# A change to a kernel

A Trainium2 kernel in raw Bass. Each change is traced through the code before it is run; then its result is given, and at the end why.

## The inputs

From the reference program:

~~~python
D_MODEL = 1024
BATCH = 1
SEQ = 512
DEPTH = 1
MEM_LEN = 256
CONV_W = 512
CONV_WIDTH = 3
ATT_HEADS = 8
ATT_DH = 64
ATT_W = ATT_HEADS * ATT_DH
MOBA_BLOCK = 256
MOBA_TOPK = 3
Q_CHUNK = 16
MEM_HEADS = 4
MEM_DH = 128
MEM_W = MEM_HEADS * MEM_DH
NUM_BUCKETS = 32
MAX_EXACT = NUM_BUCKETS // 2
MAX_DISTANCE = 1024
D_FF = 2816
FFN_CONV_WIDTH = 3
N_BRANCHES = 3
RMS_EPS = 1e-6
NEG = -1e30
IN_SPLITS = [CONV_W, CONV_W, CONV_W, ATT_W, ATT_W, ATT_W, MEM_W, D_MODEL, D_MODEL, D_MODEL]
IN_COLS = sum(IN_SPLITS)
IN_OFFSETS = list(np.cumsum(IN_SPLITS)[:-1])
HG_HEADS = 4
HG_DK = 128
HG_DV = 128
HG_WIDTH = HG_HEADS * HG_DV
SA_HEADS = 4
SA_DH = 64
SA_WIDTH = SA_HEADS * SA_DH
MEM_DH_2 = 64
MEM_WIDTH = MEM_HEADS * MEM_DH_2
MIX_WIDTH = HG_WIDTH + SA_WIDTH + MEM_WIDTH
IDX_HEADS = 8
IDX_DH = 64
TOPK_MAX = 256
N_MEM = 256
D_FF_2 = -(-8 * D_MODEL // (3 * 256)) * 256
CHUNK = 64
Q_BLOCK = 128
EPS = 1e-6
IN_WIDTH = sum(IN_SIZES)
f32 = jnp.float32
def setup_inputs(seed=0):
    out = dict(first_inputs(seed))
    for name, value in second_inputs(seed + 1).items():
        if name != "x":
            out[name + "_2"] = value
    return out
def setup_inputs(seed=0):
    import zlib
    import numpy as np
    out = dict(_drawn_inputs(seed))
    spreads = {}
    factors = {'g_mem': 7.573,
     'b_gate': 8.0,
     'ffn_conv_b': 5.857,
     'norm_mix_2': 6.531,
     'norm_mem_2': 41.967,
     'norm_ffn_2': 16.492,
     'hg_out_gain_2': 21.643,
     'sa_q_gain_2': 141.559,
     'sa_k_gain_2': 97.483,
     'mem_q_gain_2': 37.76,
     'mem_k_gain_2': 46.289}
    for name, (base, spread) in spreads.items():
        noise = np.random.default_rng([zlib.crc32(name.encode()), seed]).standard_normal(out[name].shape)
        drawn = base * np.exp(spread * noise) if base else spread * noise
        out[name] = __import__('jax').numpy.asarray(drawn.astype(out[name].dtype))
    for name, factor in factors.items():
        out[name] = (out[name] * factor).astype(out[name].dtype)
    return out
~~~

## The kernel

This version passes the check below. Parts that the changes do not touch are left out, as marked.

~~~python
import math
from contextlib import ExitStack
import numpy as np
import concourse.bass as bass
from concourse import mybir
F32 = mybir.dt.float32
F32R = mybir.dt.float32r
U8 = mybir.dt.uint8
ACT = mybir.ActivationFunctionType
ALU = mybir.AluOpType
AX = mybir.AxisListType
P = 128
# ... lines 13 to 18 left out
SLOT = 2048
COLS = SLOT // KT
DFF = 2816
FT = DFF // P
HEADS, DH = 8, 64
MHEADS, MDH = 4, 128
NB, NB_EXACT, NB_DIST = 32, 16, 1024
HG, HDK = 4, 128
SAH = 4
# ... lines 28 to 33 left out
VEC = {}
# ... lines 35 to 42 left out
LOADS = [("mem_kv", 4), ("qm", 2), ("v", 2), ("q", 2), ("k", 2), ("cc", 2), ("cv", 2), ("cb", 2),
         ("branch", 18), ("w_out", 4), ("mem_k2", 1), ("up", 22), ("down", 12), ("mem_v2", 1),
         ("iq", 2), ("idx", 1),
         ("hf", 2), ("hq", 2), ("sq", 1), ("sk", 1), ("mq", 1), ("sv", 1), ("hi", 2), ("hg", 2),
         ("w_out_2", 4), ("up_2", 22), ("down_2", 12)]
FIRST = {}
_at = 0
for _name, _n in LOADS:
    FIRST[_name] = _at
    _at += _n
NLOADS = _at
# ... lines 54 to 61 left out
TAIL = 18
NORM_HG = TAIL + 10
NLP = 4
PIECES = (0, 2, 4, KT)
LAG = 3
MEM_PRODUCTS = [72 * s // (MHEADS * TT + LAG + 1) for s in range(MHEADS * TT + LAG + 2)]
# ... lines 68 to 73 stand in the diff
CONV_AHEAD, CONV_BEHIND = 5, 4
CONV_PRODUCTS = [CONV_AHEAD + (12 * KT - CONV_AHEAD - CONV_BEHIND) * s // (HEADS * TT + LAG)
                 for s in range(HEADS * TT + LAG + 1)] + [12 * KT]
CONV_TILE = [min(s for s in range(len(CONV_PRODUCTS)) if CONV_PRODUCTS[s] >= KT * (t + 1)) for t in range(12)]
CONV_STEPS = CONV_TILE[1:10:2]
LOWS = [("mem", KT), ("x", KT), ("turn_mem", 4), ("turn_att", 4), ("conv", 4), ("merged", KT), ("mem_k2", KT),
# ... lines 80 to 90 left out
PLACE, PREVIOUS = [], []
for _m in range(NLOADS):
    _alternate = [_n for _n in range(_m) if _n not in OWN_PLACE]
    if _m in OWN_PLACE:
        PLACE.append(OWN_PLACE[_m][0])
        PREVIOUS.append(OWN_PLACE[_m][1])
    else:
        PLACE.append(len(_alternate) % 2)
        PREVIOUS.append(_alternate[-2] if len(_alternate) > 1 else None)
class Slot:
    def __init__(self, bank, before, ready, load, per=0, ready_per=0):
        self.bank, self.before, self.ready, self.load = bank, before, ready, load
        self.per, self.ready_per = per, ready_per
def plan_banks():
    used, told = [0] * 8, [0] * 8
    slot = {}
    def use(key, bank, load=None):
        if load is None:
            told[bank] += 1
        slot[key] = Slot(bank, used[bank], told[bank] if load is None else load + 1, load)
        used[bank] += 1
    def tiles(name, n, banks=(0, 1, 2, 3), first=None, per=1):
        for t in range(n):
            last = first is not None and t % per == per - 1
            use((name, t), banks[t % len(banks)], first + t // per if last else None)
# ... lines 116 to 118 left out
    def loop(name, banks, times, ends, loads):
        own = [b for c, b in enumerate(banks) if c not in ends]
        for c, b in enumerate(banks):
            if c in ends:
                slot[name, c] = Slot(b, used[b] + banks[:c].count(b), ends[c] + 1, ends[c], banks.count(b), loads)
            else:
                earlier = [x for e, x in enumerate(banks[:c]) if e not in ends].count(b)
# ... lines 126 to 143 left out
    tiles("mem_k", 4, first=0, per=2)
    use(("spread", "mem"), 6)
    tiles("mem_v", 4, (4, 5, 7, 6), first=2, per=2)
    tiles("qm", 4, first=FIRST["qm"], per=2)
# ... lines 148 to 150 left out
    tiles("v", 8, (2, 3), first=FIRST["v"], per=4)
# ... lines 152 to 155 left out
    tiles("k", 4, first=FIRST["k"], per=2)
    attention("att", HEADS * TT)
    tiles("cc", 4, (2, 3), first=FIRST["cc"], per=2)
    tiles("cv", 4, (2, 3), first=FIRST["cv"], per=2)
    tiles("cb", 4, (2, 3), first=FIRST["cb"], per=2)
    tiles("turn_att", 4)
    loop("branch", [0, 1, 2, 3, 4, 5, 6, 7] * 2, 3,
         {c: FIRST["branch"] + m for m, c in enumerate((1, 3, 7, 9, 11, 15))}, 6)
    tiles("w_out", KT, first=FIRST["w_out"], per=2)
# ... lines 165 to 168 left out
    tiles("up_second", 4, first=FIRST["up"] + 2, per=2)
# ... lines 170 to 172 left out
    tiles("mem_v2", 2, first=FIRST["mem_v2"], per=2)
    together("iq", FIRST["iq"])
    norm("x_2")
    use(("ik", 0), 6, FIRST["idx"])
    use(("iw", 0), 1)
    for w in range(len(IDX)):
        use(("idx", w), 4 + w % 4)
    tiles("turn_km", 2, (2, 3))
    tiles("hf", 4, first=FIRST["hf"], per=2)
    tiles("hq", 4, first=FIRST["hq"], per=2)
    for t in range(16):
        use((LEVEL_LOADS[t // 4], t % 4), t % 3, FIRST["sq"] + t // 4 if t % 4 == 3 else None)
# ... lines 185 to 187 left out
    for lv in range(LEVELS):
        tiles(("level", lv), 2, (4 + 2 * (lv % 2), 5 + 2 * (lv % 2)))
    attention("mem_2", 2 * SAH * TT)
    tiles("hi", 8, (2, 3), first=FIRST["hi"], per=4)
    tiles("hg", 8, (2, 3), first=FIRST["hg"], per=4)
# ... lines 193 to 196 left out
    tiles("w_out_2", KT, (4, 5, 0, 1), first=FIRST["w_out_2"], per=2)
# ... lines 198 to 202 left out
class Chain:
    def __init__(self, engine, sem):
        self.engine, self.sem, self.n, self.add = engine, sem, 0, 0
    def __call__(self, ins):
        ins.then_inc(self.sem, 1)
        self.n += 1
        self.engine.wait_ge(self.sem, self.n + self.add)
    def enter(self, i, per):
        self.start, self.per, self.add = self.n, per, i * per
    def leave(self, times):
        assert self.n - self.start == self.per, (self.n - self.start, self.per)
        self.n += self.per * (times - 1)
        self.add = 0
def build(nc, A, out):
    slot = plan_banks()
    ctx = ExitStack()
    with ctx:
# ... lines 220 to 226 left out
        raw = [at(f"raw{s}", (48 + 8 * s) * K, [SLOT]) for s in range(2)]
        w_hi = [at(f"w_hi{s}", (64 + 8 * s) * K, [SLOT], F32R) for s in range(2)]
        w_lo = [at(f"w_lo{s}", (80 + 8 * s) * K, [SLOT], F32R) for s in range(2)]
# ... lines 230 to 242 left out
        for s, own_at in enumerate((40, 56, 44, 0)):
            w_hi.append(at(f"w_hi_own{s}", AR + own_at * K, [SLOT], F32R))
            w_lo.append(at(f"w_lo_own{s}", AR + (own_at + 8) * K, [SLOT], F32R))
# ... lines 246 to 272 left out
        part = [at(f"part{s}", AR + (88 + 2 * s) * K, [S]) for s in range(2)]
# ... lines 274 to 317 left out
        row_2 = [at(f"row_2{s}", AR + (72 + 2 * s) * K, [S]) for s in range(NLP)]
        pT_2 = [at(f"pT_2{s}", AR + (46 + 50 * s) * K, [TT, P]) for s in range(2)]
        assert base + AR + 98 * K <= nc.sbuf_usable_end, (base, AR, nc.sbuf_usable_end)
        bank = [ctx.enter_context(nc.psum_tensor(f"bank{b}", [P, 512], F32)) for b in range(8)]
        def sem(name):
            return ctx.enter_context(nc.semaphore(name))
# ... lines 324 to 329 stand in the diff
        lead_in = [sem(f"lead_in{c}") for c in range(3)]
        hi_piece, lo_piece = sem("hi_piece"), sem("lo_piece")
        mem_tok_in, x_tok_in, tok_sums, mean_ready = (sem(x_) for x_ in ("mem_tok_in", "x_tok_in", "tok_sums",
                                                                         "mean_ready"))
        x_in = [sem("x_in0"), sem("x_in1")]
        vec_in, const_in, onehot_in = (sem(x_) for x_ in ("vec_in", "const_in", "onehot_in"))
# ... lines 336 to 376 left out
        def turn(key, i=None):
            return slot[key].before if i is None else slot[key].before + slot[key].per * i
        def completion(key, i=None):
            s_ = slot[key]
            value = s_.ready if i is None else s_.ready + s_.ready_per * i
            return (bank_ready[s_.bank] if s_.load is None else w_used), value
        def scores(w):
            unit, _, _, keys = UNITS[w]
            return slice(w % 2 * M, (w % 2 + 1) * M) if unit == "mem_2" else slice(0, keys)
        def values(w, width):
            return slice(w % 2 * width, (w % 2 + 1) * width) if w >= UNIT0["att"] else slice(0, width)
        def B(key):
            return bank[slot[key].bank]
        @block.sync
        def _(sp):
            def load(n):
                sp.dma_start(raw[n % 2][:, :], A["weights"][n, :, :]).then_inc(raw_full[n % 2], 16)
            def stream(first, last):
                if first % 2:
                    sp.wait_ge(lo_ready, first - 1)
                    load(first)
                    first += 1
                turns = (last - first) // 2
                with sp.Fori(0, turns) as i:
                    for c in range(2):
                        sp.wait_ge(lo_ready, first + c - 1 + 2 * i)
                        sp.dma_start(raw[c][:, :], A["weights"][bass.ds(first + c + 2 * i, 1), :, :]
                                     .rearrange("n p c -> p (n c)")).then_inc(raw_full[c], 16)
                if (last - first) % 2:
                    sp.wait_ge(lo_ready, last - 2)
                    load(last - 1)
            def toeplitz(pair):
                if pair >= 2:
                    sp.wait_ge(neg_max, UNIT0["att"] + 2 * TT * (pair - 1))
                src = A["bias_scratch"]
                for j in range(2):
                    sp.dma_start(toep[pair % 2][:, j, :],
                                 bass.AP(src.tensor, (2 * pair + j) * 1024, [[1, P], [1, 896]])
                                 ).then_inc(toep_in[pair % 2], 16)
            def lead_piece(c):
                piece = slice(PIECES[c], PIECES[c + 1])
                sp.dma_start(lead[:, piece, :, :], A["lead"][:, piece, :, :]).then_inc(lead_in[c], 16)
            def x_half(c):
                half = slice(c * KT // 2, (c + 1) * KT // 2)
                sp.dma_start(x[:, half, :], A["xT"][:, half, :]).then_inc(x_in[c], 16)
            sp.dma_start(vec[:, :], A["vec"]).then_inc(vec_in, 16)
            for c in range(3):
                lead_piece(c)
            load(1)
            load(2)
            sp.dma_start(mem_tok[:, :, :], A["mem_tok"].rearrange("(t p) d -> p t d", p=P)).then_inc(mem_tok_in, 16)
            sp.dma_start(ident[:, :], A["ident"]).then_inc(const_in, 16)
            sp.dma_start(onehot[0:NB + 1, :], A["onehot"]).then_inc(onehot_in, 16)
            sp.dma_start(relb[0:NB, :], A["rel_bias"]).then_inc(onehot_in, 16)
            x_half(0)
            sp.wait_ge(lo_ready, 2)
            load(3)
            x_half(1)
            sp.wait_ge(lo_ready, 3)
            load(4)
            sp.dma_start(x_tok[:, :, :], A["x_tok"].rearrange("(t p) d -> p t d", p=P)).then_inc(x_tok_in, 16)
            stream(5, FIRST["v"] + 2)
            sp.wait_ge(bank_free[slot["bias", 1].bank], turn(("bias", 1)) + 1)
            sp.dma_start(A["bias_scratch"], bias_row[0:HEADS, :]).then_inc(bias_saved, 16)
            sp.wait_ge(bias_saved, 16)
            toeplitz(0)
            toeplitz(1)
            stream(FIRST["v"] + 2, FIRST["cb"])
            toeplitz(2)
            stream(FIRST["cb"], FIRST["branch"])
            toeplitz(3)
            stream(FIRST["branch"], FIRST["w_out"] + 2)
            sp.wait_ge(w_used, FIRST["w_out"])
            sp.dma_start(mem2T[:, :, :], A["mem2T"][:, :, :]).then_inc(mem2_in, 16)
            stream(FIRST["w_out"] + 2, FIRST["down"] + 2)
            sp.wait_ge(w_used, FIRST["down"])
            sp.dma_start(mem2T[:, :, :], A["mem2T"][:, :, :]).then_inc(mem2_in, 16)
            stream(FIRST["down"] + 2, FIRST["idx"] + 1)
            sp.wait_ge(w_used, FIRST["mem_v2"])
            sp.dma_start(masks[:, :, :], A["masks"]).then_inc(mask_in, 16)
            sp.dma_start(causal[:, :], A["causal"]).then_inc(mask_in, 16)
            stream(FIRST["idx"] + 1, NLOADS)
            for j in range(KT):
                sp.wait_ge(bank_free[j % 4], turn(("down_2", j % 4), j // 4) + 1)
                sp.dma_start(out.rearrange("(k p) t -> k p t", p=P)[j, :, :], x[:, j, :]).then_inc(stored, 16)
            sp.wait_ge(stored, 16 * KT)
        @block.gpsimd
        def _(pool):
            nc.gpsimd.memset(ones[:, :], 1.0).then_inc(set_up, 1)
            pool.wait_ge(set_up, 1)
# ... lines 467 to 475 left out
            for u_ in (1, 3):
                last = ("O", UNIT0["mem_2"] - u_)
                pool.wait_ge(bank_free[slot[last].bank], turn(last) + 1)
# ... lines 479 to 493 left out
            nc.gpsimd.memset(skT[0][64:P, :, :], 0.0).then_inc(padded, 1)
            pool.wait_ge(padded, 5)
            pool.wait_ge(*completion(("turn_km", 1)))
            nc.gpsimd.memset(kmT[1][0:64, :, :], 0.0).then_inc(padded, 1)
            pool.wait_ge(padded, 6)
# ... lines 499 to 504 stand in the diff
            n = {"sq": 0, "heads": 0, "x": 0}
            def ready(key, i=None):
                act.wait_ge(*completion(key, i))
            def frees(key, ins):
                ins.then_inc(bank_free[slot[key].bank], 1)
            def round_w(m, i=None, per=0):
                if i is None:
                    if m >= NLOADS:
                        return
                    act.wait_ge(raw_full[m % 2], 16 * (m // 2 + m % 2))
                    if PREVIOUS[m] is not None:
                        act.wait_ge(w_used, PREVIOUS[m] + 1)
                else:
# ... lines 518 to 523 stand in the diff
                nc.scalar.activation(square[n["sq"] % 2][:, 0:src.shape[-1]], src, ACT.Square).then_inc(squared, 1)
                n["sq"] += 1
            def root(width, sem_in, value):
                act.wait_ge(sem_in, value)
                nc.scalar.activation(st[:, 1, 0:width], st[:, 0, 0:width], ACT.Sqrt).then_inc(root_ready, 1)
            def norm_root(name, tokens):
                root(tokens // P, bank_free[7], turn(("sum", name)) + 1)
            def raised(hi, src, gain, j):
                nc.scalar.activation(hi, src, ACT.Copy, scale=vcol(gain, j)).then_inc(rounded, 1)
            def keep_rms(name, dst, tokens=S):
                ready(("spread", name))
                frees(("spread", name), nc.scalar.activation(dst[:, 0:tokens], B(("spread", name))[:, 0:tokens],
                                                             ACT.Copy))
            def tokens_out(name, dst, first=0, count=TT):
                for t in range(first, first + count):
                    ready((name, t))
                    frees((name, t), nc.scalar.activation(dst(t), B((name, t))[:, 0:COLS], ACT.Copy,
                                                          scale=st[:, 5, t % TT:t % TT + 1]))
            def turned(name, tiles, dst, scale=1.0):
                for j in tiles:
                    ready((name, j))
                    nc.scalar.activation(dst(j), B((name, j))[:, :], ACT.Copy, scale=scale).then_inc(rounded, 1)
            def attention(kind, count, between=None):
                rb, tb = (row, pT) if kind in ("mem", "att") else (row_2, pT_2)
                for s in range(count + LAG):
                    if s >= LAG:
# ... lines 550 to 554 left out
                        frees(("T", w), nc.scalar.activation(
                            tb[w % 2][:, 0:keys // P, :], B(("T", w))[:, 0:keys].rearrange("p (c t) -> p c t", t=P),
                            ACT.Copy))
                    if s < count:
# ... lines 559 to 569 left out
                        scale = MDH ** -0.5 if kind == "mem" else 1.0
                        if kind == "mem_2":
                            scale = q_root[:, int(unit == "mem_2"), 0, SAH * i + h:SAH * i + h + 1]
                        nc.scalar.activation(rb[w % NLP][:, 0:keys], src, ACT.Exp, bias=mx[:, w % 8, 1:2], scale=scale,
                                             accum_out=mx[:, w % 8, 2:3]).then_inc(exp_ready, 1)
                    if between is not None:
# ... lines 576 to 586 left out
            for c in range(3):
                act.wait_ge(lead_in[c], 16)
                piece = slice(PIECES[c], PIECES[c + 1])
                nc.scalar.activation(w_hi[0][:, :].rearrange("p (k c) -> p k c", k=KT)[:, piece, :], lead[:, piece, 1, :],
                                     ACT.Copy).then_inc(hi_ready if c == 2 else hi_piece, 1)
# ... lines 592 to 599 left out
            for half_ in range(2):
                cut = slice(half_ * SLOT // 2, (half_ + 1) * SLOT // 2)
                nc.scalar.activation(w_hi[1][:, cut], raw[1][:, cut], ACT.Copy).then_inc(hi_ready if half_ else hi_piece, 1)
# ... lines 603 to 618 left out
            for m in range(2):
                for t in (2 * m, 2 * m + 1):
                    ready(("mem_v", t))
                    frees(("mem_v", t), nc.scalar.activation(mv[:, t % 2, m * COLS:(m + 1) * COLS],
                                                             B(("mem_v", t))[:, 0:COLS], ACT.Copy,
                                                             scale=st[:, 5, 8 + t % 2:9 + t % 2]))
# ... lines 625 to 628 left out
            for t in range(2):
                ready(("bias", t))
                frees(("bias", t), nc.scalar.activation(bias_row[0:HEADS, t * 512:(t + 1) * 512],
                                                        B(("bias", t))[0:HEADS, :], ACT.Copy))
# ... lines 633 to 652 left out
            for t in range(4):
                wait_own(("cb", t))
                nc.scalar.activation(br_hi[:, t, :], cy[:, t, :], ACT.Copy).then_inc(rounded, 1)
            def merged_hi(j):
                act.wait_ge(merge_add, 4 + 16 + j + 1)
                nc.scalar.activation(br_hi[:, j, :], merged[:, j, :], ACT.Copy).then_inc(rounded, 1)
# ... lines 659 to 707 left out
            def up_turn(name, it, i=None):
                for m in range(2):
# ... lines 710 to 713 left out
                    for c in (2 * m, 2 * m + 1):
# ... lines 715 to 719 left out
                        nc.scalar.activation(y[c][:, :], tap[c % 2][:, :], ACT.Identity,
                                             bias=vec[:, bass.ds(j + VEC["ffn_conv_b"], 1)],
                                             scale=vec[:, bass.ds(j + (VEC["ffn_conv_w"] + 2 * 2 * FT), 1)]
# ... lines 723 to 727 left out
                for c in range(2):
                    act.wait_ge(prod, 2 * it + (c + 1))
                    nc.scalar.activation(a_hi[:, bass.ds(1024 * it + 512 * c, 512)], y[2 + c][:, :], ACT.Copy
# ... lines 731 to 736 left out
            for g in range(4):
# ... lines 738 to 746 left out
                for j in (2 * g, 2 * g + 1):
                    ready(("down", j % 4), j // 4)
                    squares(B(("down", j % 4))[:, :])
                    frees(("down", j % 4), nc.scalar.activation(down[:, j * S:(j + 1) * S], B(("down", j % 4))[:, :],
                                                                ACT.Copy))
            norm_root("down", S + M)
            round_w(FIRST["idx"])
            act.wait_ge(rms_col, 3)
            def memory_out(key, t, bank_cols, dst, last):
                ready(key)
                ins = nc.scalar.activation(dst[:, t, :], B(key)[:, bank_cols], ACT.Copy,
                                           scale=st[:, 5, 10 + t:11 + t])
                if last:
                    frees(key, ins)
            for t in range(MT):
                memory_out(("mem_k2", 0), t, slice(t * M, (t + 1) * M), km_tok, t == MT - 1)
            for j in range(2):
                next_input("norm_mix_2", j)
            for t in range(MT):
                memory_out(("mem_v2", t), t, slice(0, M), vm, True)
# ... lines 767 to 774 left out
            nc.scalar.activation(iwT[64:64 + IDXH, :], B(("ik", 0))[64:64 + IDXH, :], ACT.Copy).then_inc(iw_rows, 1)
# ... lines 776 to 780 left out
            for t in range(TT):
                ins = nc.scalar.activation(iw[:, t, :], B(("iw", 0))[:, t * IDXH:(t + 1) * IDXH], ACT.Copy,
                                           scale=st[:, 5, 4 + t:5 + t])
            frees(("iw", 0), ins)
            for w, (i, h) in enumerate(IDX):
                ready(("idx", w))
# ... lines 787 to 789 left out
                frees(("idx", w), nc.scalar.activation(relu[w % 2][:, 0:keys], B(("idx", w))[:, 0:keys], ACT.Relu))
            def turned_heads(name, dst, gain):
                for f in range(2):
                    ready((name, f))
                    if name == "turn_sk":
                        nc.scalar.activation(dst[0][0:64, f, :], B((name, f))[0:64, :], ACT.Copy,
                                             scale=vcol(gain, 0)[0:64, :])
                        frees((name, f), nc.scalar.activation(dst[1][64:P, f, :], B((name, f))[64:P, :], ACT.Copy,
                                                              scale=vcol(gain, 0)[64:P, :]))
                        continue
                    frees((name, f), nc.scalar.activation(dst[:, f, :], B((name, f))[:, :], ACT.Copy,
                                                              scale=vcol(gain, 0)))
            round_w(FIRST["hf"] + 1)
            for odd in range(2):
                rows_ = slice(64 * odd, 64 * odd + 64)
                for f in range(2):
                    ready(("turn_km", f))
                    ins = nc.scalar.activation(kmT[odd][rows_, f, :], B(("turn_km", f))[rows_, 0:M], ACT.Copy,
                                               scale=vcol("mem_k_gain", 0)[rows_, :])
# ... lines 809 to 817 left out
            link(nc.scalar.activation(abs_z[:, :], abs_z[:, :], ACT.Exp, scale=-1.0))
# ... lines 819 to 827 left out
            nc.scalar.activation(kk[:, :], sfx[:, :], ACT.Exp, scale=-1.0).then_inc(kk_ready, 1)
            for lv in range(LEVELS):
# ... lines 830 to 838 left out
                nc.scalar.activation(pairs(z[lv % 2])[:, :, 0, :], pairs(sfx)[:, :, 0, :], ACT.Exp, scale=-1.0
# ... lines 840 to 847 left out
                if lv in (0, 3, 5):
                    round_w(FIRST["sq"] + {0: 2, 3: 3, 5: 4}[lv])
                if lv in (1, 3, 5):
                    head_root(TT * SAH)
                if lv == LEVELS - 1:
                    act.wait_ge(suffix_ready, LEVELS)
                    ready(("self", HG - 1))
                    nc.scalar.activation(kk[:, :], sfx[:, :], ACT.Exp, scale=-1.0).then_inc(decayed, 1)
                if lv in (2, 4, 6):
# ... lines 857 to 862 stand in the diff
                if s % 2 == 0 and 2 <= s <= 16:
                    if s == 2:
                        ready((("level", LEVELS - 1), 1))
                    tokens_out("hi", lambda t: v_hg[:, t % 4, t // 4 * COLS:(t // 4 + 1) * COLS], first=s // 2 - 1,
                               count=1)
                if s % 2 == 0 and 18 <= s <= 32:
# ... lines 869 to 873 left out
                    nc.scalar.activation(g_tok[t // TT][:, t % TT, :],
                                         B(("hg", t))[:, 0:COLS], ACT.Copy, scale=half_)
                    if t >= 2:
                        act.wait_ge(gate_done, t - 1)
                    ins = nc.scalar.activation(th[t % 2][:, :], B(("hg", t))[:, 0:COLS], ACT.Tanh, scale=half_)
                    frees(("hg", t), ins)
                if s == 1:
                    act.wait_ge(prefix_ready, LEVELS)
# ... lines 882 to 887 stand in the diff
                    frees(("turn_kd", c), nc.scalar.activation(kT[:, c, :, :], B(("turn_kd", c))[:, :]
                                                               .rearrange("p (h d) -> p h d", d=HDK), ACT.Copy))
                if TAIL + 6 <= s < TAIL + 10:
                    c = s - TAIL - 6
                    ready(("o_hg", c))
                    if c >= 2:
                        act.wait_ge(summed, n["sq"] - 1)
                    nc.scalar.activation(hg_sq[c % 2][:, :], B(("o_hg", c))[:, :], ACT.Square).then_inc(squared, 1)
                    n["sq"] += 1
                    frees(("o_hg", c), nc.scalar.activation(mix[:, c, MIX_HG:MIX_SA], B(("o_hg", c))[:, :], ACT.Copy))
# ... lines 898 to 904 left out
            for m in range(4):
                round_w(FIRST["w_out_2"] + m + 1)
                for j in (2 * m, 2 * m + 1):
                    if j == KT - 1:
                        round_w(FIRST["up_2"] + 1)
                    wait_own(("w_out_2", j))
# ... lines 911 to 915 left out
            def up_2_turn(name, i=None):
                it = 0 if i is None else i + 1
                if i is not None:
# ... lines 919 to 922 left out
                if i is not None:
# ... lines 924 to 926 left out
                for c in range(2):
                    act.wait_ge(prod, FT + 2 * it + (c + 1))
                    nc.scalar.activation(a_hi[:, bass.ds(1024 * it + 512 * c, 512)], y[2 + c][:, :], ACT.Copy
# ... lines 930 to 936 left out
        def _(dve):
# ... lines 938 to 945 left out
            def split_w(m, i=None, per=0):
                if i is None and m >= NLOADS:
                    return
                dve.wait_ge(hi_ready, m + 1 if i is None else m + 1 + per * i)
                nc.vector.tensor_tensor(w_lo[PLACE[m]][:, :], raw[m % 2][:, :], w_hi[PLACE[m]][:, :].bitcast(F32),
                                        ALU.subtract).then_inc(lo_ready, 1)
            def split_part(m, part):
                if part == 0:
                    dve.wait_ge(hi_ready, m + 1)
                cut = slice(part * SLOT // 2, (part + 1) * SLOT // 2)
                ins = nc.vector.tensor_tensor(w_lo[PLACE[m]][:, cut], raw[m % 2][:, cut],
                                              w_hi[PLACE[m]][:, cut].bitcast(F32), ALU.subtract)
                if part == 1:
                    ins.then_inc(lo_ready, 1)
            def add_squares(first, tokens=S, into=None):
                into = ssq if into is None else into
# ... lines 962 to 965 left out
                else:
                    dve.wait_ge(summed, n["sum"])
                    nc.vector.tensor_tensor(into[:, 0:tokens], into[:, 0:tokens], src, ALU.add).then_inc(summed, 1)
                n["sum"] += 1
            def add_two_squares():
                dve.wait_ge(squared, n["sum"] + 2)
                nc.vector.tensor_tensor(ssq[:, :], ssq[:, :], square[(n["sum"] + 1) % 2][:, :], ALU.add
                                        ).then_inc(summed, 2)
                n["sum"] += 2
            def inverse_root(width, spread=False):
# ... lines 976 to 982 left out
                last = nc.vector.scalar_tensor_tensor(out=r, in0=rr, scalar=1.5, in1=r, op0=ALU.add, op1=ALU.mult)
                if spread:
                    n["inv"] += 1
                    last.then_inc(inv_ready, 1)
                    dve.wait_ge(inv_ready, n["inv"])
                else:
                    link(last)
            def norm_scale(name, tokens, keep=None, extra=0):
                width = (tokens + extra) // P
                ready(("sum", name))
                frees(("sum", name), nc.vector.tensor_scalar(st[:, 0, 0:width], B(("sum", name))[:, 0:width],
                                                             1.0 / D, EPS, ALU.mult, ALU.add))
# ... lines 995 to 998 left out
                if keep is not None:
# ... lines 1000 to 1004 left out
            def low_part(lo, src, hi, key=None):
                n["low"] += 1
                dve.wait_ge(rounded, n["low"])
                nc.vector.tensor_tensor(lo, src, hi.bitcast(F32), ALU.subtract).then_inc(split, 1)
                if key is not None:
                    dve.wait_ge(split, n["low"])
                    dve.sem_inc(bank_free[slot[key].bank], 1)
            def low_gained(lo, src, gain, hi, j):
# ... lines 1013 to 1016 left out
            def residual(name, src, gain, next_gain, lows_free):
                spread = B(("spread", name))[:, :]
                def scale(j):
# ... lines 1020 to 1026 left out
                def add(j):
# ... lines 1028 to 1031 left out
                    nc.vector.tensor_tensor(x[:, j, :], x[:, j, :], src(j), ALU.add).then_inc(x_ready, 1)
# ... lines 1033 to 1060 left out
            def attention(kind, count, bias_of, dst, between=None):
                rb = row if kind in ("mem", "att") else row_2
                for s in range(count + LAG + 1):
# ... lines 1064 to 1074 left out
                    elif s < count:
# ... lines 1076 to 1079 left out
                        scale = -1.0
                        if kind == "mem_2":
                            scale = q_root[:, 0, 1, SAH * i + h:SAH * i + h + 1]
                        if UNITS[w][0] == "mem":
                            link(nc.vector.reduce_max(mx[:, w % 8, 0:1], S_, AX.X))
                            scale = -MDH ** -0.5
# ... lines 1086 to 1131 left out
            for c in range(3):
                piece = slice(PIECES[c], PIECES[c + 1])
                if c == 2:
                    dve.wait_ge(hi_ready, 1)
# ... lines 1136 to 1138 left out
                nc.vector.tensor_tensor(tiled(w_lo), lead[:, piece, 1, :], tiled(w_hi).bitcast(F32), ALU.subtract
                                        ).then_inc(lo_ready if c == 2 else lo_piece, 1)
                for j in range(PIECES[c], PIECES[c + 1]):
                    low_gained(mn_lo[:, j, :], lead[:, j, 0, :], "g_mem", mn_hi[:, j, :], j)
            for half_ in range(2):
                if half_:
                    dve.wait_ge(hi_ready, 2)
                else:
                    dve.wait_ge(hi_piece, 3)
                cut = slice(half_ * SLOT // 2, (half_ + 1) * SLOT // 2)
                nc.vector.tensor_tensor(w_lo[1][:, cut], raw[1][:, cut], w_hi[1][:, cut].bitcast(F32), ALU.subtract
                                        ).then_inc(lo_ready if half_ else lo_piece, 1)
# ... lines 1151 to 1196 left out
            def conv_branch(s):
# ... lines 1198 to 1209 left out
                part_, t = divmod(CONV_TILE.index(s), 4)
# ... lines 1211 to 1229 left out
            def merges(i, last=False):
                for half in range(2):
# ... lines 1232 to 1240 left out
                    for t in range(4):
# ... lines 1242 to 1246 left out
                        dve.sem_inc(bank_free[4 + t], 1)
                        dve.wait_ge(merge_add, 4 + 4 * half + t + 8 * i)
                        nc.vector.tensor_tensor(merged[:, 4 * half + t, :], merged[:, 4 * half + t, :],
                                                part[t % 2][:, :], ALU.add).then_inc(merge_add, 1)
# ... lines 1251 to 1279 left out
            def up_turn(name, it, i=None):
                for m in range(2):
# ... lines 1282 to 1288 left out
                    for c in (2 * m, 2 * m + 1):
# ... lines 1290 to 1296 left out
                        nc.vector.scalar_tensor_tensor(
                            out=y[c][:, 2:], in0=tap[c % 2][:, 0:S - 2], scalar=vec[:, bass.ds(2 * it + col, 1)],
                            in1=y[c][:, 2:], op0=ALU.mult, op1=ALU.add).then_inc(conv_done, 1)
# ... lines 1300 to 1315 left out
            for g in range(4):
# ... lines 1317 to 1323 left out
                for c in range(2) if g == 3 else ():
                    split_w(FIRST["iq"] + c)
# ... lines 1326 to 1331 left out
            split_w(FIRST["idx"])
            def head_norm(src, sq, tokens, keep=None):
# ... lines 1334 to 1337 left out
                link(nc.vector.tensor_reduce(st[:, 0, 0:width], heads(sq), AX.X, ALU.add))
                link(nc.vector.tensor_scalar(st[:, 0, 0:width], st[:, 0, 0:width], 1.0 / 64, EPS, ALU.mult, ALU.add))
                dve.sem_inc(heads_ms, 1)
                inverse_root(width)
                if keep is not None:
# ... lines 1343 to 1348 left out
            split_w(FIRST["hf"])
# ... lines 1350 to 1361 left out
            for w, (i, h) in enumerate(IDX):
                keys = P * (i + 1)
                wait_free(("idx", w))
                if w:
                    dve.wait_ge(relu_used, w)
                nc.vector.scalar_tensor_tensor(out=sel[:, i, 0:keys], in0=relu[w % 2][:, 0:keys],
                                               scalar=iw[:, i, h:h + 1], in1=sel[:, i, 0:keys], op0=ALU.mult,
                                               op1=ALU.add).then_inc(relu_used, 1)
            dve.wait_ge(relu_used, len(IDX))
            for i in range(1, TT):
                link(nc.vector.tensor_tensor(sel[:, i, P * i:P * (i + 1)], sel[:, i, P * i:P * (i + 1)], causal[:, :],
                                             ALU.add))
            def top_keys(first, last):
                for r in range(first, last):
# ... lines 1376 to 1382 left out
            for m in range(2):
                if m == 0:
                    split_w(FIRST["hf"] + 1)
# ... lines 1386 to 1388 left out
                split_w(FIRST["hf"] + m + 2)
                top_keys(5 * m, 5 * m + 5)
            for m in range(2):
                if m == 0:
                    dve.wait_ge(log_in, 4)
                    dve.wait_ge(log_ready, 1)
                    link(nc.vector.scalar_tensor_tensor(out=sfx[:, :], in0=lf[:, :], scalar=0.0, in1=abs_z[:, :],
                                                        op0=ALU.max, op1=ALU.add))
# ... lines 1397 to 1401 left out
                split_w(FIRST["hq"] + m + 2)
# ... lines 1403 to 1412 left out
            def keep_level(lv):
                l_, rows = 1 << lv, slice(0, LEVEL_ROWS[lv])
# ... lines 1415 to 1428 left out
            for lv in range(LEVELS):
# ... lines 1430 to 1440 left out
                nc.vector.tensor_tensor(pairs(lf)[:, :, 1, :], pairs(lf)[:, :, 1, :],
                                        pairs(lf)[:, :, 0, half - 1:half].to_broadcast([P, blocks, half]),
                                        ALU.add).then_inc(prefix_ready, 1)
                if lv == 0:
                    for h in range(HG):
                        keep(h, LEVELS, ("self", h))
                    for h in range(HG):
                        wait_free(("self", h))
                else:
# ... lines 1450 to 1465 stand in the diff
                        link(nc.vector.tensor_copy(
                            e_last[:, :, :], lf[:, :].rearrange("p (h c t) -> p h c t", h=HG, t=P)[:, :, :, P - 1]))
                    cut = slice((s - 4) * S, (s - 2) * S)
                    link(nc.vector.tensor_tensor(qf[:, cut], qf[:, cut], lf[:, cut], ALU.mult))
                if TAIL + 3 <= s < TAIL + 6:
# ... lines 1471 to 1475 left out
                    else:
                        for h in range(HG):
                            ins = nc.vector.scalar_tensor_tensor(
                                out=state[:, c, h, :], in0=state[:, c - 1, h, :], scalar=e_last[:, h, c:c + 1],
                                in1=B(("state", c))[:, h * HDK:(h + 1) * HDK], op0=ALU.mult, op1=ALU.add)
                        link(ins)
                    dve.sem_inc(bank_free[slot["state", c].bank], 1)
                    dve.sem_inc(state_ready, 1)
                if TAIL + 6 <= s < TAIL + 10:
                    c = s - TAIL - 6
                    dve.wait_ge(squared, n["sum"] + 1)
                    nc.vector.tensor_reduce(st[:, 0, HG * c:HG * (c + 1)], hg_sq[c % 2][:, :]
                                            .rearrange("p (h d) -> p h d", d=HDK), AX.X, ALU.add).then_inc(summed, 1)
                    n["sum"] += 1
                if s == NORM_HG - 1:
                    dve.wait_ge(summed, n["sum"])
                    link(nc.vector.tensor_scalar(st[:, 0, :], st[:, 0, :], 1.0 / HDK, EPS, ALU.mult, ALU.add))
                    dve.sem_inc(heads_ms, 1)
# ... lines 1494 to 1496 left out
                if s % 2 == 0 and 18 <= s <= 32:
# ... lines 1498 to 1500 left out
                    nc.vector.scalar_tensor_tensor(out=g_, in0=th[t % 2][:, :], scalar=1.0, in1=g_, op0=ALU.add,
# ... lines 1502 to 1518 left out
            for j in range(2, KT):
                if j < 6:
                    low_gained(mo_lo[:, j, :], B(("turn_mix", j))[:, :], "hg_out_gain", mo_hi[:, j, :], 0)
                    dve.wait_ge(split, n["low"])
                    dve.sem_inc(bank_free[slot["turn_mix", j].bank], 1)
                else:
                    turned("turn_mix", (j,), lambda j: mo_hi[:, j, :], lambda j: mo_lo[:, j, :])
            for m in range(4):
                split_w(FIRST["w_out_2"] + m + 1)
                for j in (2 * m, 2 * m + 1):
                    ready(("w_out_2", j))
                    frees(("w_out_2", j), nc.vector.tensor_tensor(x[:, j, :], B(("w_out_2", j))[:, :], x[:, j, :],
                                                                  ALU.add))
                for j in (2 * m, 2 * m + 1):
                    if j == KT - 1:
                        split_w(FIRST["up_2"] + 1)
# ... lines 1535 to 1537 left out
            split_w(FIRST["up_2"] + 2)
            wait_free(("spread", "ffn_2"))
            def up_2_turn(name, i=None):
                it = 0 if i is None else i + 1
                if i is not None:
                    split_w(FIRST["up_2"] + 4, i, 2)
# ... lines 1544 to 1547 left out
                if i is not None:
                    split_w(FIRST["up_2"] + 5, i, 2)
                else:
                    split_w(FIRST["up_2"] + 3)
# ... lines 1552 to 1567 left out
            for g in range(4):
                for m in range(3):
                    split_w(FIRST["down_2"] + 3 * g + m + 2)
                for j in (2 * g, 2 * g + 1):
                    ready(("down_2", j % 4), j // 4)
                    frees(("down_2", j % 4), nc.vector.tensor_tensor(x[:, j, :], B(("down_2", j % 4))[:, :],
                                                                     x[:, j, :], ALU.add))
        @block.tensor
        def _(pe):
            n = {"inv": 0, "heads": 0}
            def claim(key, i=None):
                if slot[key].before or i is not None:
                    pe.wait_ge(bank_free[slot[key].bank], turn(key, i))
            def done(key, ins):
                ins.then_inc(completion(key)[0], 1)
            def weights(m, i=None, per=0):
                pe.wait_ge(lo_ready, m + 1 if i is None else m + 1 + per * i)
            def product(o, lh, ll, rh, rl, first, last):
                nc.tensor.matmul(o, lh, rh, start=first, stop=False)
                nc.tensor.matmul(o, lh, rl, start=False, stop=False)
                return nc.tensor.matmul(o, ll, rh, start=False, stop=last)
            def w(m, hi, ktiles=KT):
                return (w_hi if hi else w_lo)[PLACE[m]][:, :].rearrange("p (k c) -> p k c", k=ktiles)
            def feature_tile(o, m, c, ah, al, tokens=S, ktiles=KT, fresh=None, first=True, last=True, kk_=None,
                             inside=None):
                for kt in range(kk_ or ktiles):
                    if fresh is not None:
                        pe.wait_ge(split, fresh + kt + 1)
                    cs = slice(c * P, (c + 1) * P)
                    ins = product(o[:, 0:tokens], w(m, 1, ktiles)[:, kt, cs], w(m, 0, ktiles)[:, kt, cs], ah(kt),
                                  al(kt), first and kt == 0, last and kt == (kk_ or ktiles) - 1)
                    if inside is not None:
                        inside(kt)
                return ins
            def token_tile(o, m, t, ah, al, lo=0, hi=COLS, fresh=None, inside=None):
                ts = slice(t * P, (t + 1) * P)
                for kt in range(KT):
                    if fresh is not None:
                        pe.wait_ge(split, fresh + kt + 1)
                    ins = product(o, ah[:, kt, ts], al[:, kt, ts], w(m, 1)[:, kt, lo:hi], w(m, 0)[:, kt, lo:hi],
                                  kt == 0, kt == KT - 1)
                    if inside is not None:
# ... lines 1610 to 1620 left out
            def norm_sum(name, tokens, *sources):
# ... lines 1622 to 1625 left out
                for c, col in enumerate(columns_):
# ... lines 1627 to 1636 left out
            def together(name, first, fresh, norm_name, lag):
                for step in range(KT + lag):
                    for group in ((0, 1),) if lag == 0 else ((0,), (1,)):
# ... lines 1640 to 1642 left out
                        tiles_ = [(load, c) for load in group for c in range(2)]
                        if kt == 0:
                            for load in group:
                                weights(first + load)
                                claim((name, 2 * load))
                                claim((name, 2 * load + 1))
                        pe.wait_ge(rounded, fresh + kt + 1)
                        for load, c in tiles_:
                            cs, o = slice(c * P, (c + 1) * P), B((name, 2 * load + c))[:, :]
                            nc.tensor.matmul(o, w(first + load, 1)[:, kt, cs], h_hi[:, kt, :], start=kt == 0, stop=False)
                            nc.tensor.matmul(o, w(first + load, 0)[:, kt, cs], h_hi[:, kt, :], start=False, stop=False)
                        pe.wait_ge(split, fresh + kt + 1)
                        for load, c in tiles_:
                            cs, o = slice(c * P, (c + 1) * P), B((name, 2 * load + c))[:, :]
                            ins = nc.tensor.matmul(o, w(first + load, 1)[:, kt, cs], h_lo[:, kt, :], start=False,
                                                   stop=kt == KT - 1)
                            if kt == KT - 1:
                                done((name, 2 * load + c), ins)
# ... lines 1661 to 1672 left out
            def head_pair(first):
# ... lines 1674 to 1678 left out
                for e in range(2):
                    rows = slice(64 * e, 64 * e + 64)
# ... lines 1681 to 1683 left out
            def attention(kind, count, qk, vv, between=None):
                rb, tb = (row, pT) if kind in ("mem", "att") else (row_2, pT_2)
                for s in range(count + LAG + 1):
                    if LAG <= s < count + LAG and UNITS[UNIT0[kind] + s - LAG][0] in ("mem", "mem_2"):
                        u_ = UNIT0[kind] + s - LAG
                        pe.wait_ge(exp_ready, u_ + 1)
                        pe.sem_inc(bank_free[slot["S", u_].bank], 1)
# ... lines 1691 to 1956 left out
                done(("idx", w_), nc.tensor.matmul(B(("idx", w_))[:, 0:P * (i + 1)], iq[:, h // 2, i * P:(i + 1) * P],
                                                   ik[h % 2][:, 0:P * (i + 1)], start=True, stop=True))
# ... lines 1959 to 2109 left out
                    done(key, feature_tile(B(key), FIRST["w_out_2"] + m, c, lambda kt: mo_hi[:, kt, :],
                                           lambda kt: mo_lo[:, kt, :]))
# ... lines 2112 to 2128 left out
    for lv in range(LEVELS):
# ... lines 2130 to 2137 left out
def lay_out_weights(a):
# ... lines 2139 to 2152 left out
    hq, hf, hi, hg, sq, sk, sv, iq, ik, iw, mq = (w_in2[:, o[j]:o[j + 1]] for j in range(11))
    idx = packed(np.pad(np.concatenate([ik, iw], 1), ((0, 0), (0, COLS - 72))))
# ... lines 2155 to 2197 left out
~~~

## The check

Each version is built for the chip and then run in the instruction-level simulator with its race detector on. The run must end, and the outputs must be finite and agree with the reference within bounds. A version can fail by a data race, a semaphore race, a deadlock, NaN or inf, wrong values, a read of memory that it has not written, or a refusal by the build. The simulator fills memory that was never written with NaN and refuses most reads of bytes that still belong to an earlier tile.

## Change 1, to the kernel above

~~~diff
--- before.py
+++ after.py
@@ -68,6 +68,7 @@
 VALUE_STEPS = [min(s for s in range(len(MEM_PRODUCTS)) if MEM_PRODUCTS[s] >= KT * (t + 1)) for t in range(8)]
 LEVEL_LOADS = ("sq", "sk", "mq", "sv")
 LEVEL_PRODUCTS = (32, 46, 60, 74, 88, 102, 115, 128)
+BY_DMA = range(FIRST["mq"], FIRST["w_out_2"] + 1)
 TURNS = {60: "turn_sq", 92: "turn_sk", 122: "turn_mq"}
 LEVEL_ROUNDS = (0, 0, 2, 0, 1, 0, 1)
 LEVEL_ROWS = (P, P, P, P, P - 16, P - 32, P - 64)
@@ -324,6 +325,8 @@
         raw_full = [sem(f"raw_full{s}") for s in range(2)]
         hi_ready = sem("hi_ready")
         lo_ready = sem("lo_ready")
+        minus_hi = sem("minus_hi")
+        lo_added = sem("lo_added")
         w_used = sem("w_used")
         bank_ready = [sem(f"bank_ready{b}") for b in range(8)]
         bank_free = [sem(f"bank_free{b}") for b in range(8)]
@@ -499,6 +502,14 @@
             pool.wait_ge(log_used, 1)
             nc.gpsimd.memset(skT[1][0:64, :, :], 0.0).then_inc(padded, 1)
             pool.wait_ge(padded, 7)
+            for n_, m in enumerate(BY_DMA):
+                for part in range(2):
+                    cut = slice(part * SLOT // 2, (part + 1) * SLOT // 2)
+                    pool.wait_ge(minus_hi, 2 * n_ + part + 1)
+                    nc.gpsimd.dma_start(w_lo[PLACE[m]][:, cut], raw[m % 2][:, cut], accum_op=ALU.add
+                                        ).then_inc(lo_added, 16)
+                pool.wait_ge(lo_added, 32 * (n_ + 1))
+                pool.sem_inc(lo_ready, 1)
         @block.scalar
         def _(act):
             link = Chain(act, act_step)
@@ -518,6 +529,12 @@
                     act.wait_ge(raw_full[m % 2], 16 * (m // 2 + m % 2) + 8 * per * i)
                     act.wait_ge(w_used, m - 1 + per * i)
                 nc.scalar.activation(w_hi[PLACE[m]][:, :], raw[m % 2][:, :], ACT.Copy).then_inc(hi_ready, 1)
+            def minus_part(m, part):
+                if part == 0:
+                    act.wait_ge(hi_ready, m + 1)
+                cut = slice(part * SLOT // 2, (part + 1) * SLOT // 2)
+                nc.scalar.activation(w_lo[PLACE[m]][:, cut], w_hi[PLACE[m]][:, cut].bitcast(F32), ACT.Copy,
+                                     scale=-1.0).then_inc(minus_hi, 1)
             def squares(src, after_first=False):
                 if n["sq"] >= 2:
                     act.wait_ge(summed, n["sq"] - (2 if after_first else 1))
@@ -857,6 +874,9 @@
                     name, dst, gain = (("turn_sq", sqT, "sa_q_gain"), ("turn_sk", skT, "sa_k_gain"),
                                        ("turn_mq", mqT, "mem_q_gain"))[lv // 2 - 1]
                     turned_heads(name, dst, gain)
+                if lv in (0, 3, 5):
+                    for part in range(2):
+                        minus_part(FIRST["sq"] + {0: 2, 3: 3, 5: 4}[lv], part)
             for t in range(LEVEL_PRODUCTS[LEVELS - 1] // KT, 16):
                 tokens_out("sv", lambda t: sv[:, t, :], first=t % 4, count=1)
             def value_gate_tail(s):
@@ -882,6 +902,9 @@
                     nc.scalar.activation(lf[:, :], lf[:, :], ACT.Exp).then_inc(up_ready, 1)
                 if s in (0, 8, 16, 24):
                     round_w(FIRST["hi"] + s // 8 + 1)
+                for part in range(2):
+                    if s - part in (1, 9, 17, 25):
+                        minus_part(FIRST["hi"] + s // 8 + 1, part)
                 if TAIL <= s < TAIL + 3:
                     c = s - TAIL
                     ready(("turn_kd", c))
@@ -1450,16 +1473,11 @@
                     keep_level(lv - 1)
                 if lv in (1, 3, 5):
                     head_norm(tok[1], tok_sq, S, (0, None, 1)[lv // 2])
-                if lv in (1, 4, 6):
-                    split_w(FIRST["sq"] + {1: 2, 4: 3, 6: 4}[lv])
                 top_keys(20 + sum(LEVEL_ROUNDS[:lv]), 20 + sum(LEVEL_ROUNDS[:lv + 1]))
             keep_level(LEVELS - 1)
             def value_gate_tail(s):
                 if 1 <= s <= 28 - sum(LEVEL_ROUNDS):
                     top_keys(19 + sum(LEVEL_ROUNDS) + s, 20 + sum(LEVEL_ROUNDS) + s)
-                for part_ in range(2):
-                    if s - part_ in (0, 8, 16, 24):
-                        split_part(FIRST["hi"] + (s - part_) // 8 + 1, part_)
                 if s in (4, 6):
                     if s == 4:
                         dve.wait_ge(up_ready, LEVELS + 1)
~~~

### Trace

1. The diff, hunk by hunk.
- `BY_DMA = range(FIRST["mq"], FIRST["w_out_2"] + 1)` names a run of weight loads.
- `minus_hi` and `lo_added` are new semaphores.
- Pool gains a loop: per load, two accumulating DMAs from `raw` into `w_lo`, then one `lo_ready` increment.
- ACT gains `minus_part`, which writes `-w_hi` into half of `w_lo` and increments `minus_hi`.
- ACT calls it at level steps 0, 3 and 5 for `sq+2`, `sq+3` and `sq+4`.
- ACT calls it at tail steps 1/2, 9/10, 17/18 and 25/26 for `hi+1..hi+4`.
- DVE loses `split_w` at levels 1, 4 and 6, and `split_part` in the tail.

2. Load numbers. Summing `LOADS` gives `branch` 18, `w_out` 36, `mem_k2` 40, `up` 41, `down` 63, `mem_v2` 75, `iq` 76, `idx` 78, `hf` 79, `hq` 81, `sq` 83, `sk` 84, `mq` 85, `sv` 86, `hi` 87, `hg` 89, `w_out_2` 91, `up_2` 95. `BY_DMA` is therefore 85..91, seven loads. The removed splits are 83+2, +3, +4 = 85, 86, 87 and 87+1..4 = 88..91. The new ACT calls cover the same seven: for part 0 at s=1, `s // 8 + 1` is 1; for part 1 at s=2 it is 1 too; at s=25 and 26 it is 4. No load is skipped or done twice.

3. Counts. `minus_hi` rises by 2 per load. Pool waits for 1, 2 for load 85, and 13, 14 for load 91. ACT gives 14 in all. `lo_added` rises 16 per half, and Pool waits for 32, ..., 224. Two DMAs in flight share `lo_added`. The Trainium skill's DMA page warns that an intermediate count says nothing about which data landed, but each wait here is for the full sum of all issued DMAs, so it implies both halves. `lo_ready` totals are unchanged.

4. Operands. Is an accumulating DMA legal here? It is issued from GpSimd, and the Trainium skill's DMA page gives both accumulate and cast to SWDGE. Source `raw` is F32 and destination `w_lo` is F32R, both SBUF, each half 1024 elements on 128 partitions. The page does not say in which order cast and add happen. If the source were rounded first, the low part would vanish; that remains an unresolved precision risk. The ACT write reads `w_hi` bitcast to F32 with scale -1.0, exact for already rounded values.

5. Bytes of `w_lo`. Does ACT overwrite a low part still read by PE? `round_w(m)` waits `w_used, PREVIOUS[m] + 1` before `w_hi`, and `minus_part` follows it on the same queue with `hi_ready >= m + 1`. The earlier occupant of that place has been used whole. The DMA follows `minus_hi` for its half, so it reads completed words. The contents of `OWN_PLACE` are left out, so no claim about those places is made.

6. Bytes of `raw`. Load m+2 waits `lo_ready, m + 1`. For m=86, in the middle of the run, Pool increments only after its DMAs have landed, so load 88 at `lo_ready >= 87` is held properly so long as the counts come in load order. That condition now matters, because `lo_ready` has two incrementing engines.

7. Does Pool wait on something it must supply? Its earlier waits include `set_up`, `padded`, bank counts, `turn_km` and `log_used`. The source of `log_used` is left out. On the printed lines ACT and DVE do not wait on `lo_added`, and ACT reaches `minus_part` for 85 without `lo_ready` from 85: load 85 needs `lo_ready >= 84`, given by split 83. No cycle shows.

8. Are the increments of `lo_ready` ordered at the start boundary, 84 by DVE and 85 by Pool? Load 85 was issued at `lo_ready >= 84`, which does not include split 84. ACT may be held at level 0 by a DVE result issued after split 84, but those lines are left out. This boundary stays open.

9. The end boundary, 91 by Pool and 92 by DVE. `round_w(FIRST["w_out_2"] + m + 1)` with m=0 rounds load 92. Its waits:
- `raw_full[0]` for load 92, which SP issued after `lo_ready >= 91`, that is after the increment for load 90.
- `w_used, PREVIOUS[92] + 1`. For an alternating place `PREVIOUS` is `_alternate[-2]`, at most 90, so at most `w_used >= 91`.
Neither includes Pool's increment for 91. DVE then runs `split_w(92)`: `dve.wait_ge(hi_ready, 93)`, a subtract, `.then_inc(lo_ready, 1)`. No printed DVE line waits on `lo_added` or on `lo_ready`. Before the change, both increments came from DVE in queue order; the removed `split_part` took that order with it.

10. Consequence. On the printed waits alone, at `lo_ready` = 91 with Pool's DMAs for load 91 still in flight, DVE's increment could make it 92. PE's `weights(91)` waits `lo_ready >= 92` and on those waits could pass on it, reading `w_lo` of 91 before the add has landed. SP's load 93 also waits for 92 and on those waits could overwrite `raw[1]`, which the DMA still reads. Does time close this? ACT issues the last `minus_part` at s=26, with steps to s=32 and the `turn_mix` work after, so in simulated time the DMA likely lands first. That is timing; no printed wait gives it.

11. Weighing. Loads, counts and operands agree. The likely fault is at the hand-over of `lo_ready` from Pool back to DVE: two engines increment one semaphore with no printed order, and on the printed waits the wait for 92 could be met by either. A detector that follows ordering rather than timing should report this as a semaphore race ahead of the data races that it allows. The hidden lines at the tail and the DMA rounding are the remaining uncertainty.

Verdict before the run: it fails with a semaphore race (chance of passing: 27 in 100).

### Result

The version failed with a semaphore race.

~~~text
SemaphoreRace: Pool (I-450) increments semaphore 103:lo_ready from 85 to 86 and is not ordered after SP (I-10792)'s wait for it >= 85, which can be met by DVE (I-3866) (incremented it to 85) and also by this update: on hardware the wait may pass after either.
~~~

## Trying a fix

Step 8 left this boundary open; step 9 suspected only the one at the end. SP's wait for 85 precedes load 86. DVE's split of load 84 raises `lo_ready` from 84 to 85, and Pool's `pool.sem_inc(lo_ready, 1)` for load 85 is the update from 85 to 86. Pool waits only for `minus_hi` and `lo_added`. Behind them stand ACT's rounding and load 85, which SP issued at `lo_ready` 84. So Pool is ordered neither after SP's wait nor after split 84, and its increment could arrive first and meet the wait. The repair tried here orders each hand-over after all earlier increments: Pool waits for 85 before its loop, and DVE waits for 92 before its split of load 92. Waiting in the incrementing engine covers every SP and PE reader at once.

~~~diff
--- before.py
+++ after.py
@@ -503,4 +503,5 @@
             nc.gpsimd.memset(skT[1][0:64, :, :], 0.0).then_inc(padded, 1)
             pool.wait_ge(padded, 7)
+            pool.wait_ge(lo_ready, BY_DMA.start)
             for n_, m in enumerate(BY_DMA):
                 for part in range(2):
@@ -970,4 +971,6 @@
                 if i is None and m >= NLOADS:
                     return
+                if i is None and m == BY_DMA.stop:
+                    dve.wait_ge(lo_ready, m)
                 dve.wait_ge(hi_ready, m + 1 if i is None else m + 1 + per * i)
                 nc.vector.tensor_tensor(w_lo[PLACE[m]][:, :], raw[m % 2][:, :], w_hi[PLACE[m]][:, :].bitcast(F32),
~~~

`BY_DMA.start` is 85, reached by splits 0 to 84; `BY_DMA.stop` is 92, reached by Pool's seventh increment. Both hand-overs are then ordered after every counted increment. No printed wait makes split 84 depend on Pool's loop, and ACT's fourteenth `minus_hi` comes before split 92, so a deadlock is unlikely. The remaining risks are ACT's earlier writes to `w_lo` in left-out places, orders that the removed splits gave DVE, and the rounding of the accumulating DMA. Chance of passing: 66 in 100.

The patched version passed the check.

The run confirms that the two waits clear the reported race and that the accumulating DMAs give values within bounds; the patched version was not run on a chip. The patch cures the fault and keeps the change. It gives up Pool's first DMA starting earlier. The DVE hunk was not tested alone. "Pool waits only for `minus_hi` and `lo_added`" holds inside the loop; before it Pool also waits on `padded`, `log_used` and others. Some of the lines behind those waits are left out, so the missing order rests on the message, not on the printed waits alone.

## Why change 1 failed

For a wait for at least a count, an increment that the wait did not count is safe when it is ordered after the wait, or after the increments that the wait counted. Here Pool's first increment had neither order. Before the change DVE made all these increments in its queue order, so each came after those already counted, and the totals were enough.

On a chip, if Pool's increment can precede DVE's split of load 84, load 86 could overwrite `raw[0]` during that read. How likely that is on a chip is unclear (not run).

The trace in hindsight. The forecast was right. Step 9 decided it, by the two incrementing engines, but at the hand-back between loads 91 and 92. The message names the other hand-over, which step 8 left as "This boundary stays open". Step 8 tested the two increments against each other, and that order would be enough: the patch supplies it with Pool's wait for 85. Steps 8, 9 and 10 lean on left-out lines, and step 11's ranking of the detector's reports is a guess. The result does not confirm a hazard at 91 and 92, and no run tested DVE's wait for 92 alone. Step 4's doubt about rounding before the add is answered by the patched version in the simulator only.

To carry over. When part of a counted stream moves to another engine but keeps its semaphore, check at both hand-overs that each new increment is ordered after every wait that the other engine's increments meet, or after the increments which that wait counted, not only that the totals agree.
